# A change to a kernel

A Trainium2 kernel in Tile for eight cores. Each change is traced through the code before it is run; then its result is given, and at the end why.

## The inputs

From the reference program:

~~~python
D_MODEL = 1024
BATCH = 1
SEQ = 1024
DEPTH = 1
D_CONV = D_MODEL // 2
CONV_WIDTH = 31
M_INNER = D_MODEL // 2
M_HEADS = 4
M_HEAD_DIM = M_INNER // M_HEADS
QK_CONV_WIDTH = 4
CHUNK = 64
N_GROUPS = 4
E_PER_GROUP = 8
N_EXPERTS = N_GROUPS * E_PER_GROUP
TOP_K = 2
D_EXPERT = D_MODEL // 2
EXPERT_ROWS = 128
RMS_EPS = 1e-6
LN_EPS = 1e-5
IN_WIDTHS = (D_CONV, D_CONV, M_INNER, M_INNER, M_INNER, M_INNER, M_HEADS, M_HEADS, D_MODEL, D_MODEL)
D_IN = 2 * D_CONV + 4 * M_INNER + 2 * M_HEADS + 2 * D_MODEL
kernel_name = "hybrid_conformer_mlstm_hmoe_adaln"
_drawn_inputs = setup_float32
def setup_float32(seed: int = 0) -> dict:
    key = jax.random.key(0)
    ks = jax.random.split(key, 32)
    L, D = DEPTH, D_MODEL
    def nrm(k, shape, scale):
        return jax.random.normal(k, shape, jnp.float32) * scale
    b_if = jnp.concatenate([
        nrm(ks[6], (L, M_HEADS), 0.1),
        jnp.linspace(3.0, 6.0, M_HEADS, dtype=jnp.float32)[None, :] + nrm(ks[7], (L, M_HEADS), 0.1)], axis=-1)
    return {
        "x": nrm(ks[0], (BATCH, SEQ, D), 1.0),
        "c": nrm(ks[1], (BATCH, D), 1.0),
        "w_ada": nrm(ks[2], (L, D, 6 * D), 0.5 * D ** -0.5),
        "b_ada": nrm(ks[3], (L, 6 * D), 0.02),
        "g_norm1": 1.0 + nrm(ks[4], (L, D), 0.02),
        "w_in": nrm(ks[5], (L, D, D_IN), D ** -0.5),
        "b_if": b_if,
        "conv_dw_w": nrm(ks[8], (L, CONV_WIDTH, D_CONV), CONV_WIDTH ** -0.5),
        "conv_dw_b": nrm(ks[9], (L, D_CONV), 0.02),
        "conv_ln_g": 1.0 + nrm(ks[10], (L, D_CONV), 0.02),
        "conv_ln_b": nrm(ks[11], (L, D_CONV), 0.02),
        "w_conv_out": nrm(ks[12], (L, D_CONV, D), D_CONV ** -0.5),
        "qk_conv_w": nrm(ks[13], (L, QK_CONV_WIDTH, 2 * M_INNER), QK_CONV_WIDTH ** -0.5),
        "qk_conv_b": nrm(ks[14], (L, 2 * M_INNER), 0.02),
        "m_norm_g": 1.0 + nrm(ks[15], (L, M_INNER), 0.02),
        "w_m_out": nrm(ks[16], (L, M_INNER, D), M_INNER ** -0.5),
        "w_out": nrm(ks[17], (L, D, D), D ** -0.5),
        "g_norm2": 1.0 + nrm(ks[18], (L, D), 0.02),
        "w_rg": nrm(ks[19], (L, D, N_GROUPS), D ** -0.5),
        "b_rg": nrm(ks[20], (L, N_GROUPS), 0.01),
        "w_re": nrm(ks[21], (L, D, N_EXPERTS), D ** -0.5),
        "b_re": nrm(ks[22], (L, N_EXPERTS), 0.01),
        "w_e_gate": nrm(ks[23], (L, N_EXPERTS, D, D_EXPERT), D ** -0.5),
        "w_e_up": nrm(ks[24], (L, N_EXPERTS, D, D_EXPERT), D ** -0.5),
        "w_e_down": nrm(ks[25], (L, N_EXPERTS, D_EXPERT, D), D_EXPERT ** -0.5),
        "g_final": 1.0 + nrm(ks[26], (D,), 0.02),
    }
def setup_float32(seed=0):
    import zlib
    import numpy as np
    out = dict(_drawn_inputs(seed))
    spreads = {}
    factors = {'b_ada': 2.913,
     'g_norm1': 8.0,
     'conv_dw_b': 8.0,
     'conv_ln_g': 8.0,
     'conv_ln_b': 8.0,
     'qk_conv_b': 8.0,
     'm_norm_g': 8.0,
     'g_norm2': 5.55,
     'b_rg': 8.0,
     'b_re': 8.0,
     'g_final': 2.8}
    for name, (base, spread) in spreads.items():
        noise = np.random.default_rng([zlib.crc32(name.encode()), seed]).standard_normal(out[name].shape)
        drawn = base * np.exp(spread * noise) if base else spread * noise
        out[name] = __import__('jax').numpy.asarray(drawn.astype(out[name].dtype))
    for name, factor in factors.items():
        out[name] = (out[name] * factor).astype(out[name].dtype)
    return out
def setup_inputs():
    return {k: jnp.asarray(v).astype(jnp.bfloat16) for k, v in setup_float32(0).items()}
~~~

## The kernel

This version passes the check below. Parts that the changes do not touch are left out, as marked.

~~~python
import numpy as np
import concourse.bass as bass
from concourse import mybir
from concourse.libnrt import get_dma_mask_from_physical, logical_to_physical_core_id, PhysicalAddress
RG = [list(range(8))]
NEG = -1.0e30
def input_shard_spec():
    return {}
def _const_table():
    t = np.zeros((128, 384), np.float32)
    p = np.arange(128)
    t[:, 0:128] = np.eye(128)
    t[:, 128:256] = (p[:, None] <= p[None, :])
    t[:, 256:384] = (p[:, None] < p[None, :])
    return t
def _core_table():
    t = np.zeros((8, 128, 784), np.float32)
    p = np.arange(128)
    for c in range(8):
        par, head = c & 1, c >> 1
        t[c, :, 0] = (1 - par) * 128.0 ** -0.5
        t[c, :, 1] = par * 128.0 ** -0.5
# ... lines 23 to 32 left out
def kernel(tc, ins, outs):
    nc = tc.nc
    bf, f32, f16, fr = (mybir.dt.bfloat16, mybir.dt.float32, mybir.dt.float16, mybir.dt.float32r)
    i32, u32 = mybir.dt.int32, mybir.dt.uint32
    AF, OP, AX = mybir.ActivationFunctionType, mybir.AluOpType, mybir.AxisListType
    V, S, G, T = nc.vector, nc.scalar, nc.gpsimd, nc.tensor
    ds = bass.ds
    ctab = nc.inline_tensor(_const_table(), name="ctab")
    ptab = nc.inline_tensor(_core_table(), name="ptab")
    pid = nc.sync.partition_id()
    head = (pid >> 1).with_bounds(min_val=0, max_val=3)
    x, w_in = ins["x"], ins["w_in"]
    def bcast(ap, n):
        return ap.unsqueeze(len(ap.shape)).to_broadcast(list(ap.shape) + [n])
    def exch(o, i, pat, kind, **kw):
        with tc.collective(replica_groups=RG, shared_outs=[o], sems=1) as cc:
            (r,) = cc.sems
            inc = cc.remote_dma_broadcast_einops(o, i, remote_sem=r, **{kind: pat}, **kw)
            return cc.wait_inc(r, inc, acquire=[o])
    with (
        tc.sbuf_pool(name="keep", bufs=1) as K,
        tc.psum_pool(name="ps", bufs=8) as PS,
        tc.tile_pool(name="dr", bufs=1, space=bass.MemoryType.DRAM) as DR,
    ):
        def ps(shape, dt, name):
            return PS.tile(shape, dt, name=name, tag="b")
        def warm(src, n):
            pw_ = ps([128, 512], f32, "pw_")
            for _ in range(n):
                T.matmul(pw_[:], idb[:], src, start=True, stop=True)
        F_ = tc.sbuf_pool(name="pf", bufs=1, side="right")
        PF = F_.__enter__()
        A = tc.sbuf_pool(name="pa", bufs=1)
        PA = A.__enter__()
        X_ = tc.sbuf_pool(name="px", bufs=1)
        PX = X_.__enter__()
        pidg = nc.gpsimd.partition_id()
        headg = (pidg >> 1).with_bounds(min_val=0, max_val=3)
        rowsA = PA.tile([64, 128], bf, name="rowsA")
        rowsB = PA.tile([64, 128], bf, name="rowsB")
        V.memset(rowsB[:], 0.0)
        def ld(dst, src, eng=None):
            return (eng or nc.sync).dma_start(out=dst, in_=src)
        r128 = lambda ap: ap.rearrange("(k p) -> k p", p=128)
        ct = K.tile([128, 384], f32, name="ct")
        wsrc = ins["w_ada"][0].rearrange("(k p) c -> p k c", p=128)
        wada1 = PX.tile([128, 8, 256], bf, name="wada1")
        ld(rowsA[0:8, :], r128(ins["c"][0]))
        ld(ct[:], ctab[:, :], nc.scalar)
        ld(wada1[:], wsrc[:, :, ds(pid * 256, 256)])
        wr = PX.tile([128, 8, 840], bf, name="wr")
        wada2 = PX.tile([128, 8, 512], bf, name="wada2")
        def ldw(o, n, c0, eng):
            return ld(wr[:, :, o:o + n], w_in[0][:, ds(c0, n)].rearrange("(k p) c -> p k c", p=128), eng)
        pts = K.tile([128, 12], f32, name="pts")
        ldw(384, 128, 2048 + head * 128, nc.sync)
        ld(rowsA[8:16, :], r128(ins["g_norm1"][0]), nc.scalar)
        ld(rowsA[16:64, :], r128(ins["b_ada"][0]), nc.scalar)
        ld(pts[:], ptab[:, :, 0:12][ds(pid, 1)].rearrange("o p f -> (o p) f"))
        ldw(512, 256, 3080 + pid * 256, nc.sync)
        ldw(768, 64, 2560 + pid * 64, nc.sync)
        ld(wr[:, :, 832:840], w_in[0][:, 3072:3080].rearrange("(k p) c -> p k c", p=128), nc.scalar)
        xts, xld = [], []
        for j in range(8):
            xt = PX.tile([128, 1024], bf, name="xt", bufs=7)
            xld.append(ld(xt[:], x[0][128 * j:128 * j + 128, :], nc.sync))
            xts.append(xt)
        qb = ins["qk_conv_b"][0].rearrange("(o c) -> o c", o=1)
# ... lines 101 to 108 left out
        ld(rowsB[18:22, :], ins["qk_conv_w"][0][:, ds(headg * 128 + 512, 128)], nc.gpsimd)
        ldw(256, 64, pid * 64, nc.sync)
        ldw(320, 64, 512 + pid * 64, nc.sync)
        ldw(0, 128, 1024 + head * 128, nc.sync)
        ldw(128, 128, 1536 + head * 128, nc.sync)
        late = ld(wada2[:], wsrc[:, :, ds(pid * 512 + 2048, 512)])
        pt = PA.tile([128, 784], f32, name="pt")
        ld(pt[:, 12:784], ptab[:, :, 12:784][ds(pid, 1)].rearrange("o p f -> (o p) f"))
        dww = PA.tile([128, 64], bf, name="dww")
        V.memset(dww[:], 0.0)
        ld(dww[0:31, :], ins["conv_dw_w"][0][:, ds(pid * 64, 64)])
        bdw = PA.tile([128, 64], bf, name="bdw")
        V.memset(bdw[:], 0.0)
        ld(bdw[0:1, :], ins["conv_dw_b"][0].rearrange("(o c) -> o c", o=1)[:, ds(pid * 64, 64)])
        bif8 = PA.tile([128, 8], bf, name="bif8")
        ld(bif8[:], ins["b_if"][0:1, :].to_broadcast([128, 8]))
        brt = PA.tile([128, 36], bf, name="brt")
        ld(brt[:, 0:4], ins["b_rg"][0:1, :].to_broadcast([128, 4]))
        ld(brt[:, 4:36], ins["b_re"][0:1, :].to_broadcast([128, 32]))
        xo = K.tile([128, 1024], bf, name="xo")
        ld(xo[:], x[0][ds(pid * 128, 128), :])
        wrt_b = PA.tile([128, 8, 36], bf, name="wrt_b")
        ld(wrt_b[:, :, 0:4], ins["w_rg"][0].rearrange("(k p) c -> p k c", p=128))
        ld(wrt_b[:, :, 4:36], ins["w_re"][0].rearrange("(k p) c -> p k c", p=128))
        wts = []
        def load_expert(pool, e, offs=None):
            out, dmas = [], []
            for q, (nm, key, kt, n) in enumerate((("wg", "w_e_gate", 8, 512), ("wu", "w_e_up", 8, 512), ("wd", "w_e_down", 4, 1024))):
                kw = {} if offs is None else {"offset": offs + 8192 * q}
                t = pool.tile([128, kt, n], bf, name=f"{nm}{e}", **kw)
                src = ins[key][0][ds(pid + 8 * e, 1)].rearrange("o (k p) f -> p (o k) f", p=128)
                for h in range(2):
                    sl = slice(h * kt // 2, (h + 1) * kt // 2)
                    dmas.append((t[:, sl, :], src[:, sl, :]))
                out.append(t)
            wts.append(out)
            return dmas
        def fill(pieces, behind=None):
            ds_ = [ld(*p) for p in pieces]
            if behind is not None:
                after(ds_, behind)
        def after(insts, name):
            for q in insts:
                tc.add_manual_dep(q.ins, name.ins.name, mybir.DependencyInfo(mybir.DependencyClass.Sync, mybir.DependencyReason.DATA), reason="order of loads")
        def follow(i, o):
            tc.add_manual_dep(i.ins, o.ins.name, mybir.DependencyInfo(mybir.DependencyClass.NoSync, mybir.DependencyReason.DATA), reason="order on the engine")
        wout = PF.tile([128, 8, 1024], fr, name="wout", offset=0)
# ... lines 156 to 158 left out
        ybufs = [DR.tile([1024, 512], bf, name=f"ybuf{h}") for h in range(2)]
        zt = PA.tile([128, 64], bf, name="zt")
# ... lines 161 to 164 left out
        idb = K.tile([128, 128], bf, name="idb")
        V.tensor_copy(idb[:], idf)
        nhf = K.tile([128, 8], f32, name="nhf")
        V.memset(nhf[:], -0.5)
        def rsq(out, ms, n=1):
            G.tensor_tensor(out, ms, nhf[:, 0:n], op=OP.pow)
        cols = K.tile([128, 128], f32, name="cols")
        prc = ps([128, 8], bf, "prc")
        T.transpose(prc[:], rowsA[0:8, :], idb[0:8, 0:8])
        cc8 = PA.tile([128, 8], f32, name="cc8")
        V.tensor_copy(cc8[:], prc[:])
        sc = PA.tile([128, 8], f32, name="sc")
        th = PA.tile([128, 8], f32, name="th")
        S.activation(th[:], cc8[:], AF.Tanh, scale=0.5)
        V.tensor_scalar(th[:], th[:], 1.0, 0.5, op0=OP.add, op1=OP.mult)
        V.tensor_tensor(sc[:], th[:], cc8[:], op=OP.mult)
        cs = PA.tile([128, 8, 2], f16, name="cs")
        V.tensor_copy(cs[:, :, 0], sc[:])
        V.tensor_tensor(cs[:, :, 1], sc[:], cs[:, :, 0], op=OP.subtract)
        def matvec(w, n, name):
# ... lines 185 to 188 left out
            snd = K.tile([128, n], f32, name="ms" + name)
            mt = PA.tile([128, n, 2], f32, name="mt" + name)
# ... lines 191 to 194 left out
            rcv = K.tile([128, 8, n], f32, name="mr" + name)
# ... lines 196 to 201 left out
        ss = PA.tile([128, 8], f32, name="ss")
        rstd = PA.tile([128, 8], f32, name="rstd")
        junk = PX.tile([128, 1024], bf, name="junk")
        xT = PX.tile([128, 8, 1024], fr, name="xT")
        xord, sq0 = [], []
        def x_tile(j):
            px = ps([128, 8, 128], bf, "px")
            for k in range(8):
                T.transpose(px[:, k, :], xts[j][:, 128 * k:128 * k + 128], idb[:])
            i = (V.tensor_copy if j > 1 else S.copy)(xT[:, :, 128 * j:128 * j + 128], px[:])
            xord.append(i)
            if j > 1:
                follow(i, scaled)
            i = S.activation(junk[:], xts[j][:], AF.Square, accum_out=ss[:, j:j + 1])
            if j:
                follow(i, xord[1])
            else:
                sq0.append(i)
        def rstd_half(h):
            c = slice(4 * h, 4 * h + 4)
            i = G.tensor_scalar(rstd[:, c], ss[:, c], 1.0 / 1024, 1e-6, op0=OP.mult, op1=OP.add)
            tc.add_manual_dep(i.ins, mwait.ins.name, mybir.DependencyInfo(mybir.DependencyClass.NoSync, mybir.DependencyReason.DATA), reason="after the exchange")
            rsq(rstd[:, c], rstd[:, c], 4)
        rbc = PX.tile([128, 1024], f32, name="rbc")
        def rbc_half(h):
            p1 = ps([128, 512], f32, "p1")
            for j4 in range(4):
                j = 4 * h + j4
                T.matmul(p1[:, 128 * j4:128 * j4 + 128], rstd[:, j:j + 1].to_broadcast([128, 128]), idf, start=True, stop=True)
            S.copy(rbc[:, 512 * h:512 * h + 512], p1[:])
        mod = K.tile([128, 48], f32, name="mod")
        V.tensor_tensor(mod[:, 0:16], mr1[:].rearrange("p r f -> p (r f)"), cols[:, 16:32], op=OP.add)
        a1 = K.tile([128, 8], f32, name="a1")
        V.scalar_tensor_tensor(a1[:], mod[:, 8:16], 1.0, cols[:, 8:16], op0=OP.add, op1=OP.mult)
        sh16 = K.tile([128, 8], f16, name="sh16")
        V.tensor_copy(sh16[:], mod[:, 0:8])
        wc = PX.tile([128, 8, 384], fr, name="wc")
        wt = PX.tile([128, 8, 452], fr, name="wt")
        for k in range(8):
            scaled = V.tensor_scalar(wt[:, k, 0:448], wr[:, k, 384:832], a1[:, k:k + 1], None, op0=OP.mult)
        ifm = PA.tile([128, 8, 2, 4], f32, name="ifm")
        V.tensor_tensor(ifm[:], wr[:, :, 832:840].rearrange("p k (a b) -> p k a b", a=2),
                        pts[:, 4:12].rearrange("p (a b) -> p a b", a=2).unsqueeze(1).to_broadcast([128, 8, 2, 4]), op=OP.mult)
        ifs = PA.tile([128, 8, 2], f32, name="ifs")
        V.tensor_reduce(ifs[:], ifm[:], axis=AX.X, op=OP.add)
        ifb = PA.tile([128, 8, 2], bf, name="ifb")
# ... lines 248 to 251 left out
        sht = PX.tile([128, 452], f32, name="sht")
        vt = PA.tile([128, 8, 130], fr, name="vt")
        cst = PA.tile([128, 2], f32, name="cst")
# ... lines 255 to 257 left out
        gsend = PA.tile([128, 8, 320], f16, name="gsend")
        ift = PA.tile([128, 8, 4], f32, name="ift")
        def setup_columns():
# ... lines 261 to 267 left out
            shc = PA.tile([128, 4], f32, name="shc")
            V.tensor_copy(shc[:, 0:3], psh[:, 0:3])
            V.tensor_scalar(shc[:, 3:4], shc[:, 2:3], 0.5, None, op0=OP.mult)
            nsh = PA.tile([128, 2], f32, name="nsh")
            V.tensor_scalar(nsh[:], shc[:, 0:2], -1.0, None, op0=OP.mult)
            qkb = PA.tile([128, 2], f32, name="qkb")
# ... lines 274 to 277 left out
            dw2 = PA.tile([32, 128], bf, name="dw2")
            i = V.tensor_copy(dw2[:].rearrange("p (d c) -> p d c", d=2), dww[0:32, :].unsqueeze(1).to_broadcast([32, 2, 64]))
            follow(i, xord[7])
            T.matmul(pw[:], dw2[:], idb[0:32, 0:32], start=True, stop=True)
            wl = PA.tile([128, 32], f32, name="wl")
            V.tensor_scalar(wl[:], pw[:], 0.5, None, op0=OP.mult)
            wp = PA.tile([128, 16], f32, name="wp")
# ... lines 285 to 287 left out
            D = PA.tile([128, 16, 64], f16, name="D")
# ... lines 289 to 291 left out
            for g in range(2):
                dq = PA.tile([128, 4, 128], f16, name=f"dq{g}")
# ... lines 294 to 297 left out
        x_tile(1)
        follow(sq0[0], xord[1])
        pt_ = ps([128, 450], f32, "pt_")
        for k in range(8):
# ... lines 302 to 309 left out
        for j in range(8):
# ... lines 311 to 316 left out
            if j >= 2 and j % 2 == 0:
                for k in range((j - 2) // 2 * 3, min(8, (j - 2) // 2 * 3 + 3)):
                    S.activation(wc[:, k, :], wr[:, k, 0:384], AF.Copy, scale=a1[:, k:k + 1])
            if j == 5:
                sc_ = setup_columns()
# ... lines 322 to 326 left out
            zj = PX.tile([128, 452], f32, name="zj", bufs=2)
            V.scalar_tensor_tensor(zj[:], pz[:], rstd[:, j:j + 1], sht[:], op0=OP.mult, op1=OP.add)
            S.activation(gsend[:, j, :], zj[:, 128:448], AF.Tanh, scale=0.5)
            S.copy(vt[:, j, 0:128], zj[:, 0:128])
            G.tensor_copy(ift[:, j, :], zj[:, 448:452])
        shc, nsh, qkb, D, dqs = (sc_[k] for k in ("shc", "nsh", "qkb", "D", "dqs"))
        U = PA.tile([128, 1064], f16, name="U")
        V.memset(U[:, 0:33], 0.0)
        for h in range(2):
            hs = slice(512 * h, 512 * h + 512)
            pz = ps([128, 512], f32, "pz")
            for k in range(8):
                T.matmul(pz[:], wc[:, k, 256:384], xT[:, k, hs], start=k == 0, stop=k == 7)
            tz = PX.tile([128, 512], f32, name="tz", bufs=2)
            V.tensor_tensor(tz[:], pz[:], rbc[:, hs], op=OP.mult)
            tb = PX.tile([64, 512], f32, name="tb", bufs=2)
            S.activation(tb[:], tz[64:128, :], AF.Tanh, scale=0.5, bias=shc[64:128, 3:4])
            V.tensor_scalar(tz[0:64, :], tz[0:64, :], shc[0:64, 2:3], None, op0=OP.add)
            V.scalar_tensor_tensor(U[0:64, 32 + 512 * h:544 + 512 * h], tb[:], 1.0, tz[0:64, :], op0=OP.add, op1=OP.mult)
            S.copy(U[64:128, 33 + 512 * h:545 + 512 * h], U[0:64, 32 + 512 * h:544 + 512 * h])
        qk = []
        for g in range(2):
            raw = PA.tile([128, 1032], f16, name=f"raw{g}")
            V.tensor_copy(raw[:, 0:8], nsh[:, g:g + 1].to_broadcast([128, 8]))
            qk.append(raw)
        def qk_half(g, h):
            pz = ps([128, 512], f32, "pz")
            for k in range(8):
                T.matmul(pz[:], wc[:, k, 128 * g:128 * g + 128], xT[:, k, 512 * h:512 * h + 512], start=k == 0, stop=k == 7)
            V.tensor_tensor(qk[g][:, 8 + 512 * h:520 + 512 * h], pz[:], rbc[:, 512 * h:512 * h + 512], op=OP.mult)
        bsel = PA.tile([128, 2, 4], f32, name="bsel")
        i = V.tensor_tensor(bsel[:], bif8[:].rearrange("p (a b) -> p a b", a=2), pts[:, 4:12].rearrange("p (a b) -> p a b", a=2), op=OP.mult)
        follow(i, xord[7])
        bia = PA.tile([128, 2], f32, name="bia")
        V.tensor_reduce(bia[:], bsel[:], axis=AX.X, op=OP.add)
        ig = PA.tile([128, 2, 8], f32, name="ig")
        V.tensor_tensor(ig[:].rearrange("p a j -> p j a"), ift[:, :, 0:2], ift[:, :, 2:4], op=OP.add)
        V.tensor_tensor(ig[:], ig[:], bcast(bia[:], 8), op=OP.add)
        ab = PA.tile([128, 8], f32, name="ab")
        V.scalar_tensor_tensor(ab[:], ig[:, 1, :], -1.0, ig[:, 1, :], op0=OP.mult, op1=OP.max)
        S.activation(ab[:], ab[:], AF.Exp, scale=-1.0)
        S.activation(ab[:], ab[:], AF.Ln, bias=1.0)
        lf = PA.tile([128, 8], f32, name="lf")
# ... lines 370 to 374 left out
        Fs = PA.tile([8, 256], f32, name="Fs")
# ... lines 376 to 379 left out
        off = PA.tile([8, 1], f32, name="off")
        V.tensor_copy(off[:], po[:])
        F = PA.tile([8, 128], f32, name="F")
        V.tensor_scalar(F[:], Fs[:, 0:128], off[:], None, op0=OP.add)
        gr = PA.tile([8, 128], f32, name="gr")
        V.tensor_tensor(gr[:], Fs[:, 128:256], F[:], op=OP.subtract)
        cm = PA.tile([8, 128], f32, name="cm")
        V.tensor_tensor_scan(cm[:], gr[:], gr[:], 0.0, op0=OP.max, op1=OP.max)
        onesb = PA.tile([128, 128], bf, name="onesb")
        V.memset(onesb[:], 1.0)
        csend = PA.tile([128, 8, 64], f32, name="csend")
        pcv = ps([128, 8, 64], f32, "pcv")
        for j in range(8):
# ... lines 393 to 396 left out
            if j == 3:
                ptm = ps([8, 8], f32, "ptm")
                T.matmul(ptm[:], cm[:, 127:128].to_broadcast([8, 8]), idf[0:8, 0:8], start=True, stop=True)
                tm = PA.tile([8, 8], f32, name="tm")
                V.tensor_tensor(tm[:], ptm[:], tri[0:8, 0:8], op=OP.mult)
                tms = PA.tile([8, 8], f32, name="tms")
                sl = PA.tile([8, 8], f32, name="sl")
                V.tensor_scalar(sl[:], tri[0:8, 0:8], -1.0, 1.0, op0=OP.mult, op1=OP.add)
                V.tensor_tensor(tms[:], ptm[:], sl[:], op=OP.mult)
                pmx = PA.tile([8, 1], f32, name="pmx")
                V.tensor_reduce(pmx[:], tms[:], axis=AX.X, op=OP.max)
                nM = PA.tile([8, 128], f32, name="nM")
                V.tensor_scalar(nM[:], cm[:], pmx[:], -1.0, op0=OP.max, op1=OP.mult)
                nmt = PA.tile([8, 128], f32, name="nmt")
# ... lines 411 to 414 left out
        nmb = PA.tile([128, 512], f32, name="nmb")
# ... lines 416 to 419 left out
        gc = PA.tile([128, 12], f32, name="gc")
# ... lines 421 to 424 left out
        flo = PA.tile([128, 4], f32, name="flo")
        S.activation(flo[:], gc[:, 8:12], AF.Exp)
        dgA = PA.tile([128, 2, 512], f32, name="dgA")
# ... lines 428 to 430 left out
        grcv = K.tile([128, 8, 320], f16, name="grcv")
# ... lines 432 to 434 left out
        bc = K.tile([128, 5, 8], f32, name="bc")
# ... lines 436 to 440 left out
        crcv = K.tile([128, 8, 64], f32, name="crcv")
        cwait = exch(crcv[:], csend[:], "R p S f -> S p R f", "rearrange")
        X_.__exit__(None, None, None)
        W_ = tc.sbuf_pool(name="pw", bufs=1, side="right", reuse_waits="tile")
        PW = W_.__enter__()
        Y_ = tc.sbuf_pool(name="py", bufs=1, reuse_waits="tile")
        PY = Y_.__enter__()
        wco = PW.tile([128, 4, 1024], bf, name="wco", offset=0)
        ld(wco[:], ins["w_conv_out"][0].rearrange("(k p) c -> p k c", p=128))
        wmo = PW.tile([128, 4, 1024], bf, name="wmo", offset=8192)
        ld(wmo[:], ins["w_m_out"][0].rearrange("(k p) c -> p k c", p=128))
        ex0 = load_expert(PW, 0, 16384)
        fill(ex0[0:2], cwait)
        Es = []
        for s in range(8):
            i0 = s // 2
            n = 512 - 128 * i0
            E = PY.tile([128, n], f32, name=f"E{s}")
# ... lines 459 to 462 left out
        qT = PA.tile([128, 512], f16, name="qT")
        kT = PA.tile([128, 1024], f16, name="kT")
        for g in range(2):
            dq = dqs[g]
            for h in range(2):
# ... lines 468 to 472 left out
                else:
                    qs = PY.tile([128, 2, 2, 128], f32, name="qs", bufs=2)
                    S.activation(qs[:].rearrange("p a b c -> p (a b c)"), pq[:], AF.Silu, bias=qkb[:, 0:1])
                    q0 = PY.tile([128, 2, 128], f32, name="q0", bufs=2)
# ... lines 477 to 479 left out
        P = [PY.tile([128, 512 - 128 * (q // 2)], fr, name=f"P{q}") for q in range(8)]
# ... lines 481 to 486 left out
        hs_ = PY.tile([128, 8, 128], f32, name="hs_")
# ... lines 488 to 492 left out
        den = PY.tile([128, 4], f32, name="den")
# ... lines 494 to 498 left out
        dpar = PY.tile([128, 2, 4], f32, name="dpar")
        for a in range(2):
            V.tensor_scalar(dpar[:, a, :], den[:], pts[:, 2 + a:3 + a], None, op0=OP.mult)
        for i in range(4):
            for a in range(2):
                if a:
                    S.activation(hs_[:, 2 * i + a, :], pav[i // 2][:, i % 2, 0:128], AF.Copy, scale=dpar[:, a, i:i + 1])
                else:
                    V.tensor_scalar(hs_[:, 2 * i + a, :], pav[i // 2][:, i % 2, 0:128], dpar[:, a, i:i + 1], None, op0=OP.mult)
        hrcv = K.tile([128, 8, 128], f32, name="hrcv")
        hwait = exch(hrcv[:], hs_[:], "R p S f -> S p R f", "rearrange")
        wrt = K.tile([128, 8, 36], f32, name="wrt")
        G.tensor_copy(wrt[:], wrt_b[:])
        brf = K.tile([128, 36], f32, name="brf")
        G.tensor_copy(brf[:], brt[:])
        bcf = bc[:].rearrange("p m k -> p (m k)")
        hml = K.tile([128, 3, 40], bf, name="hml")
        hmr = K.tile([128, 40], f32, name="hmr")
# ... lines 517 to 521 left out
        sel = K.tile([120, 40], bf, name="sel")
# ... lines 523 to 526 left out
        hmT = K.tile([120, 128], bf, name="hmT")
        S.copy(hmT[:], phm[:])
        def row_bc(dst, m, behind=None):
            for h in range(2):
                pb = ps([128, 512], f32, "pb")
                for k4 in range(4):
                    c = 8 * m + 4 * h + k4
                    i = T.matmul(pb[:, 128 * k4:128 * k4 + 128], sel[:, c:c + 1].to_broadcast([120, 128]), hmT[:], start=True, stop=True)
                    if behind is not None:
                        follow(i, behind)
                S.copy(dst[:, 512 * h:512 * h + 512], pb[:])
        def layer_stats(pool, src, n, out, name):
            st = pool.tile([128, 6], f32, name="bn" + name, bufs=2)
            V.bn_stats(st[:], src)
            V.bn_aggr(out, st[:])
        mv = PY.tile([128, 2], f32, name="mv")
        layer_stats(PY, crcv[:].rearrange("p r c -> p (r c)"), 512, mv[:], "c")
        rs = PY.tile([128, 1], f32, name="rs")
        V.tensor_scalar(rs[:], mv[:, 1:2], 1e-5, None, op0=OP.add)
        rsq(rs[:], rs[:])
        un = PY.tile([128, 512], f32, name="un")
        V.tensor_scalar(un[:], crcv[:].rearrange("p r c -> p (r c)"), mv[:, 0:1], rs[:], op0=OP.subtract, op1=OP.mult)
        pu = ps([128, 4, 128], f32, "pu")
        uT = PY.tile([128, 4, 128], f32, name="uT")
        uh = PY.tile([128, 2, 4, 128], bf, name="uh")
        for k in range(4):
            T.transpose(pu[:, k, :], un[:, 128 * k:128 * k + 128], idf)
        for k in range(4):
            S.activation(uT[:, k, :], pu[:, k, :], AF.Silu, scale=cols[:, 64 + k:65 + k], bias=cols[:, 68 + k:69 + k])
        row1 = PW.tile([128, 1024], f32, name="row1", offset=65536)
        row_bc(row1[:], 0)
        hm = PY.tile([128, 4, 128], f32, name="hm")
        hv = hrcv[:].rearrange("p (h a) c -> p h a c", a=2)
        V.tensor_tensor(hm[:], hv[:, :, 0, :], hv[:, :, 1, :], op=OP.add)
        mh = PY.tile([128, 4, 2], f32, name="mh")
        for h in range(4):
            layer_stats(PY, hm[:, h, :], 128, mh[:, h, :], "h")
        rh = PY.tile([128, 4], f32, name="rh")
        hstat = V.tensor_scalar(rh[:], mh[:, :, 1], 1e-5, None, op0=OP.add)
        rsq(rh[:], rh[:], 4)
        follow(V.tensor_copy(uh[:, 0], uT[:]), hstat)
        V.tensor_tensor(uh[:, 1], uT[:], uh[:, 0], op=OP.subtract)
        pyas = []
        for h in range(2):
            hs = slice(512 * h, 512 * h + 512)
            pya = ps([128, 512], f32, "pya")
            for k in range(8):
                T.matmul(pya[:], uh[:, k // 4, k % 4, :], wco[:, k % 4, hs], start=k == 0, stop=k == 7)
            pyas.append(pya)
        for h in range(4):
            V.tensor_scalar(hm[:, h, :], hm[:, h, :], mh[:, h, 0:1], rh[:, h:h + 1], op0=OP.subtract, op1=OP.mult)
        ho = PY.tile([128, 512], f32, name="un")
# ... lines 579 to 581 left out
        hT = PY.tile([128, 2, 4, 128], bf, name="hT")
        for k in range(4):
            T.transpose(ph[:, k, :], ho[:, 128 * k:128 * k + 128], idf)
        mg5 = PY.tile([128, 4], f32, name="mg5")
# ... lines 586 to 590 left out
        for h in range(2):
            pya = pyas[h]
            t1 = PY.tile([128, 512], f32, name="t1", bufs=2)
            t1i = V.scalar_tensor_tensor(t1[:].rearrange("p (r c) -> p r c", r=2), grcv[:, 2 * h:2 * h + 2, 0:256], 1.0,
                                   pya[:].rearrange("p (r c) -> p r c", r=2), op0=OP.add, op1=OP.mult)
            t1s.append(t1)
            follow(t1i, hdone)
        mg = PY.tile([128, 1024], f32, name="hs_")
        for h in range(2):
            hs = slice(512 * h, 512 * h + 512)
            pyb = ps([128, 512], f32, "pyb")
            for k in range(8):
                T.matmul(pyb[:], hT[:, k // 4, k % 4, :], wmo[:, k % 4, hs], start=k == 0, stop=k == 7)
            t2 = PY.tile([128, 512], f32, name="t2", bufs=2)
            V.scalar_tensor_tensor(t2[:].rearrange("p (r c) -> p r c", r=2), grcv[:, 4 + 2 * h:6 + 2 * h, 0:256], 1.0,
                                   pyb[:].rearrange("p (r c) -> p r c", r=2), op0=OP.add, op1=OP.mult)
            G.tensor_tensor(mg[:, hs], t1s[h][:], t2[:], op=OP.add)
        pmTs = []
        for h in range(2):
# ... lines 610 to 617 left out
        B_ = tc.sbuf_pool(name="pb", bufs=1, reuse_waits="tile")
        PB = B_.__enter__()
        fill(ex0[2:], hwait)
        fill(load_expert(PW, 1, 40960), hwait)
        W2_ = tc.sbuf_pool(name="pw2", bufs=1, side="right", reuse_waits="tile")
        PW2 = W2_.__enter__()
        ex2 = load_expert(PW2, 2)
        fill(ex2[:4], hwait)
        gtb = K2.tile([128, 2, 1024], f32, name="gtb")
        mT = PB.tile([128, 8, 128], fr, name="mT")
        for h in range(2):
            (S.copy if h else V.tensor_copy)(mT[:, 4 * h:4 * h + 4, :], pmTs[h][:])
        x1 = K2.tile([128, 1024], f32, name="x1")
        s22 = PB.tile([128, 2], f32, name="s22")
        for h in range(2):
            hs = slice(512 * h, 512 * h + 512)
            py = ps([128, 512], f32, "py")
            for k in range(8):
                T.matmul(py[:], mT[:, k, :], wout[:, k, hs], start=k == 0, stop=k == 7)
            V.tensor_tensor(x1[:, hs], py[:], row1[:, hs], op=OP.mult)
            V.tensor_tensor(x1[:, hs], x1[:, hs], xo[:, hs], op=OP.add)
            jk = PB.tile([128, 512], bf, name="jk")
            S.activation(jk[:], x1[:, hs], AF.Square, accum_out=s22[:, h:h + 1])
        rows2 = PB.tile([128, 2, 1024], f32, name="rows2")
        row_bc(rows2[:, 0], 1)
        row_bc(rows2[:, 1], 2)
        s2 = PB.tile([128, 1], f32, name="s2")
# ... lines 645 to 647 left out
        h2 = PB.tile([128, 1024], f32, name="h2")
        V.tensor_scalar(h2[:, 0:512], x1[:, 0:512], s2[:], None, op0=OP.mult)
        S.activation(h2[:, 512:1024], x1[:, 512:1024], AF.Copy, scale=s2[:])
        h2b = PB.tile([128, 1024], bf, name="h2b")
        for h, eng in ((0, V), (1, G)):
            hs = slice(512 * h, 512 * h + 512)
            tm_ = PB.tile([128, 512], f32, name=f"h2m{h}")
            if h:
                eng.tensor_tensor(tm_[:], h2[:, hs], rows2[:, 0, hs], op=OP.mult)
            else:
                eng.scalar_tensor_tensor(tm_[:], x1[:, hs], s2[:], rows2[:, 0, hs], op0=OP.mult, op1=OP.mult)
            eng.tensor_tensor(h2b[:, hs], tm_[:], rows2[:, 1, hs], op=OP.add)
        h2all = DR.tile([1024, 1024], bf, name="h2all")
        exch(h2all[:], h2b[:], "R p f -> S (R p) f", "repeat")
        h2T = PB.tile([128, 8, 128], f32, name="h2T")
        for h in range(2):
# ... lines 664 to 666 left out
            for k4 in range(4):
                k = 4 * h + k4
                if h:
                    S.activation(h2T[:, k, :], pmT[:, k4, :], AF.Identity, scale=bc[:, 1, k:k + 1], bias=bc[:, 2, k:k + 1])
                else:
                    V.tensor_scalar(h2T[:, k, :], pmT[:, k4, :], bc[:, 1, k:k + 1], bc[:, 2, k:k + 1], op0=OP.mult, op1=OP.add)
        pl = ps([128, 36], f32, "pl")
        for k in range(8):
            routed = T.matmul(pl[:], h2T[:, k, :], wrt[:, k, :], start=k == 0, stop=k == 7)
        lg = PB.tile([128, 36], f32, name="lg")
        V.tensor_tensor(lg[:], pl[:], brf[:], op=OP.add)
        gm = PB.tile([128, 1], f32, name="gm")
        V.tensor_reduce(gm[:], lg[:, 0:4], axis=AX.X, op=OP.max)
        oh = PB.tile([128, 4], f32, name="oh")
        V.tensor_scalar(oh[:], lg[:, 0:4], gm[:], None, op0=OP.is_equal)
        tg = PB.tile([128, 4], f32, name="tg")
        V.tensor_scalar(tg[:], lg[:, 0:4], gm[:], None, op0=OP.subtract)
        S.activation(tg[:], tg[:], AF.Tanh, scale=0.5)
        tq = PB.tile([128, 4], f32, name="tq")
        V.tensor_scalar(tq[:], tg[:], -1.0, 1.0, op0=OP.mult, op1=OP.add)
        V.reciprocal(tq[:], tq[:])
        V.scalar_tensor_tensor(tg[:], tg[:], 1.0, tq[:], op0=OP.add, op1=OP.mult)
        pg = PB.tile([128, 1], f32, name="pg")
        V.tensor_reduce(pg[:], tg[:], axis=AX.X, op=OP.add)
        V.reciprocal(pg[:], pg[:])
        pen = PB.tile([128, 4], f32, name="pen")
        V.tensor_scalar(pen[:], oh[:], -1.0, -NEG, op0=OP.add, op1=OP.mult)
        lm = PB.tile([128, 4, 8], f32, name="lm")
# ... lines 695 to 697 left out
        m8 = PB.tile([128, 8], f32, name="m8")
        V.max(m8[:], lmf)
        dd = PB.tile([128, 2], f32, name="dd")
        V.tensor_tensor(dd[:, 0:1], m8[:, 0:1], m8[:, 1:2], op=OP.subtract)
        V.tensor_scalar(dd[:, 1:2], dd[:, 0:1], -1.0, None, op0=OP.mult)
        S.activation(dd[:], dd[:], AF.Tanh, scale=0.5)
        V.tensor_scalar(dd[:], dd[:], 1.0, 0.5, op0=OP.add, op1=OP.mult)
        V.tensor_scalar(dd[:], dd[:], pg[:], None, op0=OP.mult)
        e1 = PB.tile([128, 32], f32, name="e1")
        e2 = PB.tile([128, 32], f32, name="e2")
        V.tensor_scalar(e1[:], lmf, m8[:, 0:1], dd[:, 0:1], op0=OP.is_equal, op1=OP.mult)
        V.tensor_scalar(e2[:], lmf, m8[:, 1:2], dd[:, 1:2], op0=OP.is_equal, op1=OP.mult)
        rsend = PB.tile([128, 8, 4], f32, name="rsend")
        V.tensor_tensor(rsend[:].rearrange("p s e -> p e s"), e1[:].rearrange("p (e s) -> p e s", e=4), e2[:].rearrange("p (e s) -> p e s", e=4), op=OP.add)
        rw = K2.tile([128, 8, 4], f32, name="rw")
        wi = exch(rw[:], rsend[:], "R p S f -> S p R f", "rearrange")
        row_bc(gtb[:, 0], 3, routed)
        row_bc(gtb[:, 1], 4, routed)
        ex3 = load_expert(PF, 3, 0)
        fill(ex3[:2])
        fill(ex3[2:4], wi)
        B_.__exit__(None, None, None)
        M_ = tc.sbuf_pool(name="pm", bufs=1, reuse_waits="tile")
        PC = M_.__enter__()
        iot = PC.tile([128, 640], f16, name="iot")
        G.iota(iot[:], pattern=[[1, 640]], base=0, channel_multiplier=0, allow_small_or_imprecise_dtypes=True)
        base = PC.tile([128, 4], f32, name="base")
        G.iota(base[:], pattern=[[128, 4]], base=1, channel_multiplier=0, allow_small_or_imprecise_dtypes=True)
        ones_b = PC.tile([128, 128], bf, name="ones_b")
        V.memset(ones_b[:], 1.0)
        stri_b = PC.tile([128, 128], bf, name="stri_b")
        V.tensor_copy(stri_b[:], stri)
        tw = PC.tile([128, 8, 9], bf, name="tw")
# ... lines 731 to 733 left out
        ind = PC.tile([128, 8, 4], bf, name="ind")
# ... lines 735 to 741 left out
        wtok = PC.tile([128, 8], f32, name="wtok")
# ... lines 743 to 746 left out
        rks = PC.tile([128, 9, 4], f32, name="rks")
        V.tensor_copy(rks[:], prk[:])
        rk = rks[:, 0:8, :]
        t0 = PC.tile([128, 8, 4], f32, name="t0")
        t1_ = PC.tile([128, 8, 4], f32, name="t1_")
        isx = PC.tile([128, 8, 4], f32, name="isx")
        slot = PC.tile([128, 8], f32, name="slot")
        slx = PC.tile([128, 8], f32, name="slx")
# ... lines 755 to 760 left out
        oh = PC.tile([128, 8, 512], bf, name="oh")
        for j in range(8):
            V.tensor_scalar(oh[:, j, :], iot[:, 0:512], slot[:, j:j + 1], None, op0=OP.is_equal)
        def index(p_, n, iug, ius, wsl, name, tiles=None):
            sl, ix = tiles or (PC.tile([128, n, 9], f32, name="sl" + name), PC.tile([128, n], f32, name="ix" + name))
            V.tensor_copy(sl[:], p_)
            V.scalar_tensor_tensor(ix[:], sl[:, :, 0], 128.0, sl[:, :, 1], op0=OP.mult, op1=OP.add)
            V.tensor_copy(iug[:], ix[:])
            V.tensor_scalar(ix[:], ix[:], 2048.0, None, op0=OP.add)
            V.scalar_tensor_tensor(ix[:], sl[:, :, 4], -2048.0, ix[:], op0=OP.mult, op1=OP.add)
            V.tensor_copy(ius[:], ix[:])
            V.tensor_tensor(wsl[:], sl[:, :, 2], sl[:, :, 3], op=OP.add)
            return sl
        gathers = []
        def fetch(iug, c, name, bufs=1, xg=None):
            xg = xg or PC.tile([128, 1024], bf, name=name, bufs=bufs)
            gathers.append(G.indirect_dma_start(out=xg[:], out_offset=None, in_=h2all[:], in_offset=bass.IndirectOffsetOnAxis(ap=iug[:, c:c + 1], axis=0)))
            return xg
        def scatter(ys, h, ius, c):
            return G.indirect_dma_start(out=ybufs[h][:], out_offset=bass.IndirectOffsetOnAxis(ap=ius[:, c:c + 1], axis=0),
                                        in_=ys[:], in_offset=None, bounds_check=1023, oob_is_err=False)
        def turn(xg, name, eng, bufs=1, xT=None):
            pxg = ps([128, 8, 128], bf, "pxg")
            for k in range(8):
                T.transpose(pxg[:, k, :], xg[:, 128 * k:128 * k + 128], idb[:])
            xT = xT or PC.tile([128, 8, 128], bf, name=name, bufs=bufs)
            eng(xT[:], pxg[:])
            return xT
        def gate_up(e, xT, mask, name, bufs=1):
            wg, wu, wd = wts[e]
            pg_ = ps([128, 512], f32, "pg_")
            pu_ = ps([128, 512], f32, "pu_")
            for fs in (slice(0, 512),):
                for (w, p_) in ((wg, pg_), (wu, pu_)):
                    for k in range(8):
                        T.matmul(p_[:, fs], xT[:, k, :], w[:, k, fs], start=k == 0, stop=k == 7)
            sg = PC.tile([128, 512], f32, name="sg" + name, bufs=bufs)
            if mask is None:
                S.activation(sg[:], pg_[:], AF.Silu)
            hb = PC.tile([128, 512], bf, name="hb" + name, bufs=bufs)
            if mask is None:
                V.tensor_tensor(hb[:], sg[:], pu_[:], op=OP.mult)
            else:
                for fs in (slice(0, 256), slice(256, 512)):
                    S.activation(sg[:, fs], pg_[:, fs], AF.Silu)
                    V.scalar_tensor_tensor(hb[:, fs], sg[:, fs], mask, pu_[:, fs], op0=OP.mult, op1=OP.mult)
            return hb
        def turn_h(hb, hT, eng):
            phb = ps([128, 4, 128], bf, "phb")
            for f in range(4):
                T.transpose(phb[:, f, :], hb[:, 128 * f:128 * f + 128], idb[:])
            eng(hT, phb[:])
        iug = PC.tile([128, 4], u32, name="iug")
        ius = PC.tile([128, 4], u32, name="ius")
        wsl = PC.tile([128, 4], f32, name="wsl")
        pi = ps([128, 4, 9], f32, "pi")
        for e in range(4):
            for j in range(8):
                T.matmul(pi[:, e, :], oh[:, j, 128 * e:128 * e + 128], tw[:, j, :], start=j == 0, stop=j == 7)
        index(pi[:], 4, iug, ius, wsl, "m")
        xgs = [fetch(iug, e, "xg", 4) for e in range(4)]
        ov = PC.tile([128, 5], f32, name="ov")
        V.memset(ov[:, 0:1], 0.0)
        V.tensor_scalar(ov[:, 1:5], rks[:, 8, :], -128.0, 0.0, op0=OP.add, op1=OP.max)
        cn = PC.tile([1, 4], f32, name="cn")
        V.tensor_scalar(cn[:], ov[0:1, 1:5], 0.0, None, op0=OP.is_gt)
        for e in range(2, -1, -1):
            V.scalar_tensor_tensor(cn[:, e:e + 1], cn[:, e + 1:e + 2], 2.0, cn[:, e:e + 1], op0=OP.mult, op1=OP.add)
        for e in range(1, 4):
            V.tensor_tensor(ov[:, e + 1:e + 2], ov[:, e + 1:e + 2], ov[:, e:e + 1], op=OP.add)
        cni = PC.tile([1, 1], i32, name="cni")
        V.scalar_tensor_tensor(cni[:], ov[0:1, 4:5], 16.0, cn[:, 0:1], op0=OP.mult, op1=OP.add)
        ovb = PC.tile([128, 4], f32, name="ovb")
        V.tensor_scalar(ovb[:], ov[:, 0:4], -127.0, None, op0=OP.add)
        V.tensor_tensor(t1_[:], rk, ovb[:].unsqueeze(1).to_broadcast([128, 8, 4]), op=OP.add)
        V.tensor_tensor(isx[:], isx[:], t1_[:], op=OP.mult)
        V.tensor_reduce(slx[:], isx[:], axis=AX.X, op=OP.add)
        V.tensor_scalar(slx[:], slx[:], -1.0, None, op0=OP.add)
        ohx = PC.tile([128, 8, 128], bf, name="ohx")
        xt_ = (PC.tile([128, 1], u32, name="ugx"), PC.tile([128, 1], u32, name="usx"), PC.tile([128, 1], f32, name="wsx"))
        slb = (PC.tile([128, 1, 9], f32, name="slx_"), PC.tile([128, 1], f32, name="ixx"))
        xgx = PC.tile([128, 1024], bf, name="xgx")
        xTx = PC.tile([128, 8, 128], bf, name="xTx")
        ya = PC.tile([128, 1024], f32, name="ya")
        G.memset(ya[:], 0.0)
        def xindex(sx):
            for j in range(8):
                V.tensor_scalar(ohx[:, j, :], iot[:, 0:128], sx[:, j:j + 1], None, op0=OP.is_equal)
            pix = ps([128, 1, 9], f32, "pi")
            for j in range(8):
                T.matmul(pix[:, 0, :], ohx[:, j, :], tw[:, j, :], start=j == 0, stop=j == 7)
            sl = index(pix[:], 1, *xt_, "x", slb)
            return xt_, sl, fetch(xt_[0], 0, None, xg=xgx)
        scat = [[], []]
        def apart(i, h):
            for o in scat[h]:
                tc.declare_no_dep(i.ins, o.ins, reason="the blocks of a core hold disjoint tokens")
            scat[h].append(i)
        def xpass(t, sl, e):
            hb = gate_up(e, xTx, sl[:, 0, 5 + e:6 + e], "x")
            hT = PC.tile([128, 4, 128], bf, name="hTx")
            turn_h(hb, hT[:], V.tensor_copy)
            for h in range(2):
                hs = slice(512 * h, 512 * h + 512)
                pd = ps([128, 512], f32, "pd")
                for f in range(4):
                    T.matmul(pd[:], hT[:, f, :], wts[e][2][:, f, hs], start=f == 0, stop=f == 3)
                V.scalar_tensor_tensor(ya[:, hs], pd[:], t[2][:], ya[:, hs], op0=OP.mult, op1=OP.add)
        def xout(t):
            for h in range(2):
                ys = PC.tile([128, 512], bf, name="ysx", bufs=2)
                V.tensor_tensor(ys[:], ya[:, 512 * h:512 * h + 512], gtb[:, 0, 512 * h:512 * h + 512], op=OP.mult)
                i = scatter(ys, h, t[1], 0)
                apart(i, h)
        word = nc.values_load(cni[0:1, 0:1], min_val=0, max_val=16399)
        with tc.If((word >> 4) > 128):
            slx2 = PC.tile([128, 8], f32, name="slx2")
            V.tensor_copy(slx2[:], slx[:])
            with tc.For_i(128, word >> 4, 128):
                V.tensor_scalar(slx2[:], slx2[:], -128.0, None, op0=OP.add)
                t, sl, xg = xindex(slx2)
                turn(xg, None, V.tensor_copy, xT=xTx)
                for e in range(4):
                    xpass(t, sl, e)
                xout(t)
                V.memset(ya[:], 0.0)
        t, sl, xg = first = xindex(slx)
        fill(ex2[4:] + ex3[4:], gathers[-1])
        hall = PC.tile([128, 4, 4, 128], bf, name="oh")
        xTs, hbs = [], []
        xTs.append(turn(xgs[0], "xT", V.tensor_copy, 2))
        for e in range(4):
            if e < 3:
                xTs.append(turn(xgs[e + 1], "xT", S.copy if e == 0 else V.tensor_copy, 2))
            hbs.append(gate_up(e, xTs[e], None, "", 2))
            if e == 3:
                turn(first[2], None, V.tensor_copy, xT=xTx)
            if e:
                turn_h(hbs[e - 1], hall[:, e - 1], V.tensor_copy)
        turn_h(hbs[3], hall[:, 3], V.tensor_copy)
        for pair in range(2):
            with tc.If((word & (3 << 2 * pair)) > 0):
                for e in (2 * pair, 2 * pair + 1):
                    with tc.If((word & (1 << e)) > 0):
                        xpass(t, sl, e)
        with tc.If(word > 0):
            xout(t)
        yrs = [PW.tile([128, 8, 512], bf, name=f"yr{h}", offset=8192 * h) for h in range(2)]
        with tc.collective(replica_groups=RG, shared_outs=[yrs[0][:], yrs[1][:]], sems=2) as cc:
            incs = []
            for h in range(2):
                hs = slice(512 * h, 512 * h + 512)
                for e in range(4):
                    ys = PC.tile([128, 512], bf, name="ys", bufs=4)
                    pd = ps([128, 512], f32, "pd")
                    for f in range(4):
                        T.matmul(pd[:], hall[:, e, f, :], wts[e][2][:, f, hs], start=f == 0, stop=f == 3)
                    V.scalar_tensor_tensor(ys[:], pd[:], wsl[:, e:e + 1], gtb[:, 0, hs], op0=OP.mult, op1=OP.mult)
                    i = scatter(ys, h, ius, e)
                    apart(i, h)
                incs.append(cc.remote_dma_broadcast_einops(yrs[h][:], ybufs[h][:].rearrange("(s p) f -> p s f", p=128), remote_sem=cc.sems[h], rearrange="R p S f -> S p R f"))
            for h in range(2):
                cc.wait_inc(cc.sems[h], incs[h], acquire=[yrs[h][:]])
        M_.__exit__(None, None, None)
        D_ = tc.sbuf_pool(name="pd", bufs=1, reuse_waits="tile")
        PC = D_.__enter__()
        x2 = PC.tile([128, 1024], f32, name="x2")
        x2g = PC.tile([128, 1024], f32, name="x2g")
        s33 = PC.tile([128, 2], f32, name="s33")
        for h in range(2):
            hs = slice(512 * h, 512 * h + 512)
            pyr = ps([128, 512], f32, "pyr")
            for r in range(6):
                T.matmul(pyr[:], idb[:], yrs[h][:, r, :], start=r == 0, stop=r == 5)
            for r in (6, 7):
                V.tensor_tensor(x1[:, hs], yrs[h][:, r, :], x1[:, hs], op=OP.add)
            if h == 0:
                warm(yrs[0][:, 0, :], 8)
            V.tensor_tensor(x2[:, hs], pyr[:], x1[:, hs], op=OP.add)
            jk2 = PC.tile([128, 512], bf, name="jk2")
            S.activation(jk2[:], x2[:, hs], AF.Square, scale=1.0 / 32, accum_out=s33[:, h:h + 1])
            V.tensor_tensor(x2g[:, hs], x2[:, hs], gtb[:, 1, hs], op=OP.mult)
        s3 = PC.tile([128, 1], f32, name="s3")
        V.scalar_tensor_tensor(s3[:], s33[:, 0:1], 1e-6, s33[:, 1:2], op0=OP.add, op1=OP.add)
        rsq(s3[:], s3[:])
        obs = [PC.tile([128, 512], bf, name=f"ob{h}") for h in range(2)]
        V.tensor_scalar(obs[0][:], x2g[:, 0:512], s3[:], None, op0=OP.mult)
        S.activation(obs[1][:], x2g[:, 512:1024], AF.Copy, scale=s3[:])
        with tc.collective(replica_groups=RG, shared_outs=[o[:] for o in yrs], sems=2) as cc:
            for arm in tc.SwitchCoreId([mybir.EngineType.Pool]):
                rank = arm.logical % 8
                phys = [logical_to_physical_core_id(arm.logical - rank + q, arm.node_id_4) for q in range(8)]
                masks = [get_dma_mask_from_physical(q, phys[0]) for q in phys]
                to = PhysicalAddress.from_phys(phys[0])
                for h in range(2):
                    cc.remote_dma(yrs[h][:, rank, :], obs[h][:], remote_sem=cc.sems[h], pid=to.pnc, routing_id=to.rid, dma_engine_mask=masks[rank])
                for h in range(2):
                    if rank == 0:
                        cc.wait_inc(cc.sems[h], sum(m.bit_count() for m in masks), acquire=[yrs[h][:]])
        for h in range(2):
            (nc.sync if h else nc.scalar).dma_start(out=outs[0][0].rearrange("(r p) d -> p r d", p=128)[:, :, 512 * h:512 * h + 512], in_=yrs[h][:])
        D_.__exit__(None, None, None)
        K2_.__exit__(None, None, None)
        W2_.__exit__(None, None, None)
        W_.__exit__(None, None, None)
        F_.__exit__(None, None, None)
~~~

## The check

Each version is built for the chip and then run in the instruction-level simulator with its race detector on. The run must end, and the outputs must be finite and agree with the reference within bounds. A version can fail by a data race, a semaphore race, a deadlock, NaN or inf, wrong values, a read of memory that it has not written, or a refusal by the build. The simulator fills memory that was never written with NaN and refuses most reads of bytes that still belong to an earlier tile. Tile gives a tile its slot at its first write; tiles of one tag take their slots in the order in which the code first writes them, while other ready work may be reordered; a deadlock over slots is found when the kernel is built.

## Change 1, to the kernel above

~~~diff
--- before.py
+++ after.py
@@ -933,32 +933,39 @@
             for r in range(6):
                 T.matmul(pyr[:], idb[:], yrs[h][:, r, :], start=r == 0, stop=r == 5)
             for r in (6, 7):
-                V.tensor_tensor(x1[:, hs], yrs[h][:, r, :], x1[:, hs], op=OP.add)
+                i = V.tensor_tensor(x1[:, hs], yrs[h][:, r, :], x1[:, hs], op=OP.add)
+                if h and r == 6:
+                    follow(i, half0)
             if h == 0:
                 warm(yrs[0][:, 0, :], 8)
             V.tensor_tensor(x2[:, hs], pyr[:], x1[:, hs], op=OP.add)
             jk2 = PC.tile([128, 512], bf, name="jk2")
             S.activation(jk2[:], x2[:, hs], AF.Square, scale=1.0 / 32, accum_out=s33[:, h:h + 1])
-            V.tensor_tensor(x2g[:, hs], x2[:, hs], gtb[:, 1, hs], op=OP.mult)
+            half0 = V.tensor_tensor(x2g[:, hs], x2[:, hs], gtb[:, 1, hs], op=OP.mult)
         s3 = PC.tile([128, 1], f32, name="s3")
         V.scalar_tensor_tensor(s3[:], s33[:, 0:1], 1e-6, s33[:, 1:2], op0=OP.add, op1=OP.add)
         rsq(s3[:], s3[:])
-        obs = [PC.tile([128, 512], bf, name=f"ob{h}") for h in range(2)]
-        V.tensor_scalar(obs[0][:], x2g[:, 0:512], s3[:], None, op0=OP.mult)
-        S.activation(obs[1][:], x2g[:, 512:1024], AF.Copy, scale=s3[:])
-        with tc.collective(replica_groups=RG, shared_outs=[o[:] for o in yrs], sems=2) as cc:
+        cuts = (slice(0, 256), slice(256, 640), slice(640, 1024))
+        ob = [PC.tile([128, c.stop - c.start], bf, name=f"ob{i}") for i, c in enumerate(cuts)]
+        fin = [PW.tile([128, 8, c.stop - c.start], bf, name=f"fin{i}", offset=16384 + 16 * c.start) for i, c in enumerate(cuts)]
+        for i, c in enumerate(cuts):
+            if i == 1:
+                S.activation(ob[i][:], x2g[:, c], AF.Copy, scale=s3[:])
+            else:
+                V.tensor_scalar(ob[i][:], x2g[:, c], s3[:], None, op0=OP.mult)
+        with tc.collective(replica_groups=RG, shared_outs=[o[:] for o in fin], sems=3) as cc:
             for arm in tc.SwitchCoreId([mybir.EngineType.Pool]):
                 rank = arm.logical % 8
                 phys = [logical_to_physical_core_id(arm.logical - rank + q, arm.node_id_4) for q in range(8)]
                 masks = [get_dma_mask_from_physical(q, phys[0]) for q in phys]
                 to = PhysicalAddress.from_phys(phys[0])
-                for h in range(2):
-                    cc.remote_dma(yrs[h][:, rank, :], obs[h][:], remote_sem=cc.sems[h], pid=to.pnc, routing_id=to.rid, dma_engine_mask=masks[rank])
-                for h in range(2):
+                for h in range(3):
+                    cc.remote_dma(fin[h][:, rank, :], ob[h][:], remote_sem=cc.sems[h], pid=to.pnc, routing_id=to.rid, dma_engine_mask=masks[rank])
+                for h in range(3):
                     if rank == 0:
-                        cc.wait_inc(cc.sems[h], sum(m.bit_count() for m in masks), acquire=[yrs[h][:]])
-        for h in range(2):
-            (nc.sync if h else nc.scalar).dma_start(out=outs[0][0].rearrange("(r p) d -> p r d", p=128)[:, :, 512 * h:512 * h + 512], in_=yrs[h][:])
+                        cc.wait_inc(cc.sems[h], sum(m.bit_count() for m in masks), acquire=[fin[h][:]])
+        for h, c in enumerate(cuts):
+            (nc.sync if h % 2 else nc.scalar).dma_start(out=outs[0][0].rearrange("(r p) d -> p r d", p=128)[:, :, c], in_=fin[h][:])
         D_.__exit__(None, None, None)
         K2_.__exit__(None, None, None)
         W2_.__exit__(None, None, None)
~~~

### Trace

1. The hunks, in the diff's order.
 - Half loop: the residual add for `r == 6` of the second half gets `follow(i, half0)`, a NoSync edge on VectorE. The `x2g` multiply is now named `half0`.
 - `obs` (two tiles of 512 columns) becomes `ob` (256, 384 and 384 columns) in pool `pd`.
 - New tiles `fin0..2` in `PW`, shapes [128, 8, 256/384/384] bf16, at offsets `16384 + 16 * c.start`.
 - Final scaling: pieces 0 and 2 on VectorE, piece 1 on ScalarE.
 - Last collective: `shared_outs` is `fin` instead of `yrs`, `sems=3`, three `remote_dma` per core, three waits on rank 0.
 - Output: three DMAs reading `fin[h][:]` instead of two reading `yrs[h][:]`.

2. The order edge. Could `half0` be unbound, or could the edge close a cycle? For h=0 the condition `if h and r == 6` is false, so nothing reads the name. For h=1 it still holds the h=0 instruction, because its reassignment comes at the end of the trip. That instruction needs `x2[:, 0:512]`, which needs `pyr` of h=0 and both h=0 adds into `x1`. None of these needs anything of the second half. The edge points back in program order on one engine, and it closes no cycle.

3. The cuts. Pieces are 0..256, 256..640 and 640..1024, so the 1024 columns are covered once. `ob` widths are 256, 384 and 384. Total bytes per partition are 512 + 768 + 768 = 2048, equal to the two former tiles of 1024.
 Piece 1 straddles column 512, so it needs both halves of `x2g`. `s3` already depends on `s33` of both halves, and `x2g` is written for h=0 and h=1 before the scaling lines. All bytes have a writer under the name `x2g`. The operands are SBUF on both engines, with `s3[:]` as a [128, 1] scalar. This is legal.

4. Placement of `fin`. Bytes per partition:
 - `fin0`: 16384 + 16*0 = 16384, size 8*256*2 = 4096, end 20480.
 - `fin1`: 16384 + 4096 = 20480, size 8*384*2 = 6144, end 26624.
 - `fin2`: 16384 + 10240 = 26624, size 6144, end 32768.
 The three abut without overlap. `yrs` occupies 0..8192 and 8192..16384. `load_expert(PW, 0, 16384)` put `wg0` at 16384..24576, `wu0` at 24576..32768 and `wd0` at 32768..40960. So `fin` covers exactly `wg0` and `wu0`, and leaves `wd0` alone. The pool already reaches past 65536 through `row1`, so no space is added.

5. Could a remote write into `fin` on core 0 strike weights that core 0 still reads? The readers are `gate_up(0, ...)` in the main loop and `xpass(t, sl, 0)` under the conditions.
 The main one produces `hbs[0]`, then `hall[:, 0]`, then the matmuls before `scatter(ys, h, ius, 0)`. The conditional one feeds `ya`, then `xout(t)`, then a scatter. The looped one ends in `xout` likewise. Core 0 sends `ybufs[h]` with `remote_dma_broadcast_einops` after those scatters, since the send reads `ybufs`.
 Each other core sums `yrs[h]` after `cc.wait_inc(cc.sems[h], incs[h], acquire=[yrs[h][:]])`, which includes core 0's part. Both halves feed `s33`, then `s3`, then `ob`, and `ob` feeds the new send. A chain of data therefore orders the weight reads on core 0 before any arrival in `fin`. The suspicion closes at the `ob` source of `cc.remote_dma`.

6. Semaphore counts on rank 0. For each h, eight cores send one piece with mask `masks[rank]`. The wait is `sum(m.bit_count() for m in masks)` on `cc.sems[h]`, and h runs over 3 with `sems=3`. Each semaphore receives one message from each of the eight ranks, and each piece has its own semaphore. No wait can be met by another piece's increments.

7. Who writes `fin` on each core? The destination is `pid=to.pnc, routing_id=to.rid`, with `to = PhysicalAddress.from_phys(phys[0])`. In every arm the destination core is logical rank 0.
 - Rank 0: slices `fin[h][:, 0, :]` to `fin[h][:, 7, :]` arrive from ranks 0 to 7. All eight slices of each piece are covered, and `if rank == 0:` waits with `acquire=[fin[h][:]]`.
 - Rank 1: it sends to core 0's `fin[h][:, 1, :]`. Nothing arrives in its own `fin`, and its arm has no wait.
 - Rank 4 and rank 7: the same as rank 1, with slices 4 and 7 on core 0.
 No memset, copy or DMA elsewhere writes `fin`; the tile lines are followed only by the collective and the output DMA.

8. Who reads `fin`? The output lines are outside the `SwitchCoreId` arms and carry no rank condition: `dma_start(out=outs[0][0]..., in_=fin[h][:])`. All eight cores run them. On cores 1 to 7 the first of them, on the scalar queue, reads `fin0[:]`: 128 partitions, 4096 bytes each, at 16384..20480. On those cores the last write to these bytes was the load of `wg0`, under that tile's name. `fin1` covers the end of `wg0` and the start of `wu0`; `fin2` covers the rest of `wu0`.

9. Did the earlier code have the same read without a writer? It read `yrs[h][:]`. On every core `yrs` had been filled by the broadcast exchange, with `S -> S p R f` style delivery to every destination and `wait_inc(..., acquire=[yrs[h][:]])` outside any rank condition. Cores 1 to 7 then read finite bytes owned by `yrs`. Their values were not the final result, yet they had been written under that name. The move to `fin` removes this local fill, and nothing replaces it.

10. Can the declaration stand for a write? `shared_outs=[o[:] for o in fin]` names the destinations of remote data; on cores 1 to 7 it moves no byte. The printed acquisition is inside `if rank == 0:`. Whether the builder marks the bytes in some other way is not printed, and the Trainium skill does not say. The check states that most reads of bytes that still belong to an earlier tile are refused, and the bytes of `wg0` and `wu0` fit that. If the hand-over instead clears them to never-written state, the DMA reads unwritten memory, and the class is the same.

11. Output DMA form. Each piece writes `[:, :, c]` of the rearranged output, with inner runs of 512 or 768 bytes; 8 runs per partition over 128 partitions gives 1024 runs. Split over 16 engines this is 64 each, far below the 65,535 limit in the Trainium skill's DMA page. Columns are disjoint, so the three DMAs never write the same bytes. Nothing fails here.

12. Weighing. Steps 2, 3, 5, 6 and 11 find no race, cycle or wrong count, and core 0 gets a complete result. The fault of steps 7 and 8 is met on seven cores on every schedule: the output DMA reads `fin` tiles that those cores never receive, over bytes last written as `wg0` and `wu0`. Only an unseen marking of the destinations could hide it. The forecast is a refused read of another tile's bytes.

Verdict before the run: it reads memory that it has not written, or goes out of bounds (chance of passing: 19 in 100).

### Result

The version read memory that it had not written, or went out of bounds.

~~~text
concourse.bass_interp.WorkerFailure: Worker process crashed during simulation: 2 (exit code 1), 3 (exit code 1), 4 (exit code 1), 5 (exit code 1), 6 (exit code 1), 7 (exit code 1), 8 (exit code 1)
Worker 2 raised RuntimeError: Attempt to read data for sbuf tensor fin0_2433 (id: 302) accessed memory that's potentially conflicting with
- wg0_937 (line 138, id: 112)
(The other workers' errors are in this exception's `raised`, and on stderr.)
~~~

## Trying a fix

Steps 7 and 8 found this fault. The message's `fin0_2433` is `fin0`, still conflicting with `wg0_937`, and workers 2 to 8 are likely cores 1 to 7. A repair must write every `fin` tile locally, on every core, before the last collective.

~~~diff
--- before.py
+++ after.py
@@ -925,4 +925,8 @@
         D_ = tc.sbuf_pool(name="pd", bufs=1, reuse_waits="tile")
         PC = D_.__enter__()
+        cuts = (slice(0, 256), slice(256, 640), slice(640, 1024))
+        fin = [PW.tile([128, 8, c.stop - c.start], bf, name=f"fin{i}", offset=16384 + 16 * c.start) for i, c in enumerate(cuts)]
+        for f_ in fin:
+            G.memset(f_[:], 0.0)
         x2 = PC.tile([128, 1024], f32, name="x2")
         x2g = PC.tile([128, 1024], f32, name="x2g")
@@ -946,7 +950,5 @@
         V.scalar_tensor_tensor(s3[:], s33[:, 0:1], 1e-6, s33[:, 1:2], op0=OP.add, op1=OP.add)
         rsq(s3[:], s3[:])
-        cuts = (slice(0, 256), slice(256, 640), slice(640, 1024))
         ob = [PC.tile([128, c.stop - c.start], bf, name=f"ob{i}") for i, c in enumerate(cuts)]
-        fin = [PW.tile([128, 8, c.stop - c.start], bf, name=f"fin{i}", offset=16384 + 16 * c.start) for i, c in enumerate(cuts)]
         for i, c in enumerate(cuts):
             if i == 1:
~~~

Each memset gives its `fin` tile the bytes of `wg0` and `wu0` on every core, after their last local readers, so the output DMAs read zeros on seven cores and the result on core 0. The new risk is a peer's send landing before core 0's memset. `shared_outs` should order that, as it had to order the earlier overwrite of `yrs` after its local reads. The space total is unchanged, so a pass is likely. Chance of passing: 88 in 100.

The patched version passed the check.

The pass confirms that local writes under the `fin` names end the refused read, that the pool still fits, and that no race with the arrivals is reported; the patched version was not run on a chip. It cures the refused read and keeps the three cuts, but ranks 1 to 7 now output zeros. "must write every `fin` tile locally, on every core" is too strong: rank 0 receives all slices, and output DMAs on rank 0 alone were another place to mend (not run).

## Why change 1 failed

The rule that decides, from the check: most reads of bytes that still belong to an earlier tile are refused, as the output DMA's read of `fin0` was here. The message shows that neither `shared_outs` nor an announced wait counts as a write of them on a core that receives nothing. Before the change the broadcast exchange had filled `yrs` on every core, which protected the output lines. A chip would likely have copied stale weights on seven cores (not run).

The trace in hindsight. The forecast was right. Steps 7 and 8 decided it: one destination core, and output DMAs with no rank condition. Step 9 rightly named the fill that was lost.

Step 10 rested on unknown builder behaviour, whether declaring `shared_outs` marks the bytes. The message settles that for this read: it did not on those cores. It also settles the choice left open there, since the refusal names an earlier tile as the owner rather than unwritten memory. Steps 5 and 6 cover rank 0, and the patched version, which keeps the cuts, the offsets and the counts, passed with right values.

To carry over. When a receive buffer that every core had filled is replaced by a new tile which only one core receives into, check each read of it that runs on all cores for a local write under that tile's name.
